# A change to a kernel

A Trainium2 kernel in raw Bass. Each change is traced through the code before it is run; then its result is given, and at the end why.

## The inputs

From the reference program:

~~~python
D_MODEL = 1024
BATCH = 1
SEQ = 1024
DEPTH = 2
GRID_W = 64
CTX_LEN = 256
Q_BLOCK = 128
ROPE_BASE = 10000.0
RMS_EPS = 1e-6
LN_EPS = 1e-5
MLA_HEADS = 8
MLA_Q_LORA = 384
MLA_KV_LORA = 256
MLA_NOPE = 64
MLA_ROPE = 32
MLA_V = 64
MLA_QK = MLA_NOPE + MLA_ROPE
MLA_SCALE = MLA_QK ** -0.5
HEAD_DIM = 64
GQA_HEADS = 8
GQA_KV_HEADS = 2
GQA_GROUP = GQA_HEADS // GQA_KV_HEADS
GQA_SCALE = HEAD_DIM ** -0.5
MIX_WIDTH = MLA_HEADS * MLA_V + GQA_HEADS * HEAD_DIM
IN_SPLITS = (MLA_Q_LORA,
             MLA_Q_LORA + MLA_KV_LORA,
             MLA_Q_LORA + MLA_KV_LORA + MLA_ROPE,
             MLA_Q_LORA + MLA_KV_LORA + MLA_ROPE + GQA_HEADS * HEAD_DIM,
             MLA_Q_LORA + MLA_KV_LORA + MLA_ROPE + (GQA_HEADS + GQA_KV_HEADS) * HEAD_DIM)
IN_COLS = MLA_Q_LORA + MLA_KV_LORA + MLA_ROPE + (GQA_HEADS + 2 * GQA_KV_HEADS) * HEAD_DIM
N_GROUPS = 4
EXPERTS_PER_GROUP = 8
N_EXPERTS = N_GROUPS * EXPERTS_PER_GROUP
TOP_K = 2
D_FF_EXPERT = 512
MOE_BLOCK = 128
def setup_inputs(seed: int = 0) -> dict:
    key = jax.random.key(seed)
    ks = jax.random.split(key, 26)
    f32 = jnp.float32
    L, D = DEPTH, D_MODEL
    def nrm(k, shape, scale):
        return jax.random.normal(k, shape, f32) * scale
    return {
        "x": nrm(ks[0], (BATCH, SEQ, D), 1.0),
        "c": nrm(ks[1], (BATCH, D), 1.0),
        "ctx": nrm(ks[2], (BATCH, CTX_LEN, D), 1.0),
        "c_ctx": nrm(ks[3], (D,), 1.0),
        "w_ada": nrm(ks[4], (L, D, 6 * D), D ** -0.5),
        "b_ada": nrm(ks[5], (L, 6 * D), 0.02),
        "w_in": nrm(ks[6], (L, D, IN_COLS), D ** -0.5),
        "g_q_a": 1.0 + nrm(ks[7], (L, MLA_Q_LORA), 0.02),
        "w_q_b": nrm(ks[8], (L, MLA_Q_LORA, MLA_HEADS * MLA_QK), MLA_Q_LORA ** -0.5),
        "g_kv_a": 1.0 + nrm(ks[9], (L, MLA_KV_LORA), 0.02),
        "w_kv_b": nrm(ks[10], (L, MLA_KV_LORA, MLA_HEADS * (MLA_NOPE + MLA_V)), MLA_KV_LORA ** -0.5),
        "g_gqa_q": 1.0 + nrm(ks[11], (L, HEAD_DIM), 0.02),
        "g_gqa_k": 1.0 + nrm(ks[12], (L, HEAD_DIM), 0.02),
        "w_o": nrm(ks[13], (L, MIX_WIDTH, D), MIX_WIDTH ** -0.5 * BETA),
        "ln1_g": 1.0 + nrm(ks[14], (L, D), 0.02),
        "ln1_b": nrm(ks[15], (L, D), 0.02),
        "w_router_grp": nrm(ks[16], (L, D, N_GROUPS), D ** -0.5),
        "b_router_grp": nrm(ks[17], (L, N_GROUPS), 0.01),
        "w_router_exp": nrm(ks[18], (L, D, N_EXPERTS), D ** -0.5),
        "b_router_exp": nrm(ks[19], (L, N_EXPERTS), 0.01),
        "w_gate": nrm(ks[20], (L, N_EXPERTS, D, D_FF_EXPERT), D ** -0.5),
        "w_up": nrm(ks[21], (L, N_EXPERTS, D, D_FF_EXPERT), D ** -0.5),
        "w_down": nrm(ks[22], (L, N_EXPERTS, D_FF_EXPERT, D), D_FF_EXPERT ** -0.5 * BETA),
        "ln2_g": 1.0 + nrm(ks[23], (L, D), 0.02),
        "ln2_b": nrm(ks[24], (L, D), 0.02),
    }
def setup_inputs(seed=0):
    import zlib
    import numpy as np
    out = dict(_drawn_inputs(seed))
    spreads = {}
    factors = {'ctx': 4.284,
     'g_q_a': 8.0,
     'g_kv_a': 8.0,
     'g_gqa_q': 8.0,
     'g_gqa_k': 8.0,
     'b_router_grp': 8.0,
     'b_router_exp': 6.266}
    for name, (base, spread) in spreads.items():
        noise = np.random.default_rng([zlib.crc32(name.encode()), seed]).standard_normal(out[name].shape)
        drawn = base * np.exp(spread * noise) if base else spread * noise
        out[name] = __import__('jax').numpy.asarray(drawn.astype(out[name].dtype))
    for name, factor in factors.items():
        out[name] = (out[name] * factor).astype(out[name].dtype)
    return out
~~~

## The kernel

This version passes the check below. Parts that the changes do not touch are left out, as marked.

~~~python
import numpy as np
import concourse.bass as bass
from concourse import mybir
from contextlib import ExitStack, contextmanager
F32 = mybir.dt.float32
I32 = mybir.dt.int32
F32R = mybir.dt.float32r
ALU = mybir.AluOpType
ACT = mybir.ActivationFunctionType
AX = mybir.AxisListType
P = 128
D = 1024
SEQ = 1024
CTX = 256
DEPTH = 2
KC = D // P
CT = CTX // P
LT = SEQ // P
NT = CT + LT
# ... lines 20 to 23 left out
H_MLA, QLORA, KVLORA, NOPE, ROPE, VD = 8, 384, 256, 64, 32, 64
QK = NOPE + ROPE
MLA_SCALE = QK ** -0.5
H_GQA, H_KV, HD = 8, 2, 64
GQA_SCALE = HD ** -0.5
HEADS = H_MLA + H_GQA
# ... lines 30 to 43 left out
        self.eng, self.sem, self.base, self.n = eng, sem, 0, 0
# ... lines 45 to 66 left out
        new_semaphore = cx.enter_context(semaphores(nc))
# ... lines 68 to 81 left out
        block = cx.enter_context(nc.Block())
# ... lines 83 to 98 left out
        def _(act):
            act.dma_start(ccol[:, 0, :], A["c_ctx"].rearrange("(p a) -> p a", a=KC)).then_inc(small, 16)
            act.dma_start(ccol[:, 1, :], A["c"][0].rearrange("(p a) -> p a", a=KC)).then_inc(small, 16)
            act.dma_start(brow[:, :], A["b_ada"].rearrange("l n -> (l n)").partition_broadcast(2)).then_inc(small, 16)
            act.dma_start(S["x_s"][0:CTX, :], A["ctx"][0]).then_inc(copied, 16)
            act.dma_start(S["x_s"][CTX:CTX + SEQ, :], A["x"][0]).then_inc(copied, 16)
            act.wait_ge(small, 49)
            nc.scalar.activation(scol[:, :, :].rearrange("p a s -> p s a"), ccol[:, :, :], ACT.Silu).then_inc(silu_done, 1)
            act.wait_ge(copied, 33)
# ... lines 108 to 123 left out
        def _(dve):
            dve.wait_ge(small, 49)
            for layer in range(DEPTH):
                with dve.Fori(0, per) as i:
                    for u in range(BUF):
                        dve.wait_ge(mm_done, (i + layer * per) * BUF + u + 2)
                        cols = bass.ds((i * BUF + u) * NW + layer * 6 * D, NW)
                        nc.vector.tensor_tensor(row[:, cols], ps[0:2, u, :], brow[:, cols], ALU.add).then_inc(evac, 1)
def projections(nc, A, S, C, layer):
    last_layer = layer == DEPTH - 1
    ZW = Z_ALL // 3
    with ExitStack() as cx:
        new_semaphore = cx.enter_context(semaphores(nc))
        def sb(name, shape, dt=F32):
            return cx.enter_context(nc.sbuf_tensor(f"{name}{layer}", shape, dt))
        def sem(name, start=1):
            return new_semaphore(f"{name}{layer}", start)
# ... lines 141 to 172 left out
        tp = [cx.enter_context(nc.psum_tensor(f"tp{b}_{layer}", [P, 4, P], F32)) for b in range(2)]
# ... lines 174 to 177 left out
        t_full, freed, hi_done = sem("t_full"), [sem("freed0"), sem("freed1")], sem("hi_done")
# ... lines 179 to 184 left out
        block = cx.enter_context(nc.Block())
# ... lines 186 to 245 left out
        def _(act):
# ... lines 247 to 269 left out
            def part_b1(t, g):
# ... lines 271 to 278 left out
                kv = up[:, 2, :].rearrange("p (h d) -> p h d", h=4)
# ... lines 280 to 312 left out
        def _(dve):
            ch = Chain(dve, dve_step)
            def turn(dst, src, heads, half, table, tile):
# ... lines 316 to 336 left out
            def part_b1(t, g):
# ... lines 338 to 345 left out
                kv = up[:, 0, :].rearrange("p (h d) -> p h d", h=4)
# ... lines 347 to 410 left out
        def _(pe):
            ident = C["ident"]
            def bank_free(b, n):
                pe.wait_ge(freed[b], n + 1)
            def part_x(t, taken):
                pe.wait_ge(x_loaded, 16 * (t + 1) + 1)
                for b in range(2):
# ... lines 418 to 420 left out
                    ins.then_inc(t_full, 1)
            def groups(jobs, taken, between=None):
                for n, job in enumerate(jobs):
# ... lines 424 to 427 left out
                    ins.then_inc(t_full, 1)
# ... lines 429 to 466 left out
            def part_heads(t, taken, between=None):
# ... lines 468 to 471 left out
                kk = gk2[:, :, :, :, :].bitcast(F32).rearrange("p a h b d -> p (a h b d)")
                groups([[(k_tok[:, h, :], QK) for h in range(4)], [(k_tok[:, h, :], QK) for h in range(4, 8)],
                           [(q_tok[:, h, :], QK) for h in range(4)], [(q_tok[:, h, :], QK) for h in range(4, 8)],
                           [(gg[:, bass.ts(j, P)], P) for j in range(4)], [(gg[:, bass.ts(j, P)], P) for j in range(4, 8)],
                           [(kk[:, bass.ts(j, P)], P) for j in range(2)], [(kk[:, bass.ts(j, P)], P) for j in range(2, 4)]], taken, between)
# ... lines 477 to 481 left out
            with pe.Fori(1, NT) as t:
                taken = 1 + 6 * (t - 1)
                part_x(t, taken)
                part_z(t, 0, taken)
                part_b1(t - 1, taken + 1)
                part_up(t - 1, taken + 1)
                part_z(t, 1)
                part_heads(t - 1, taken + 2, lambda k: part_z(t, 2, chunks=[k]))
            taken = 1 + 6 * (NT - 1)
# ... lines 491 to 723 stand in the diff
    dve.wait_ge(ch.sem, ch.base + ch.n + 1)
    nc.vector.memset(filler, 0.0)
    rstd = rs_wait(nc.vector.bn_aggr(mv[:, :], stats[:, :, :]))
    ch.link(nc.vector.tensor_scalar(u[:, :], u[:, :], mv[:, 0:1], rstd, ALU.subtract, ALU.mult))
    ch.link(nc.vector.tensor_tensor(u[:, :], u[:, :], gain, ALU.mult))
    return nc.vector.tensor_tensor(out, u[:, :], bias, ALU.add)
def pool_rstd(nc, pool, C, mv, veps, rstd, mv_ready, eps_done, rstd_ready, t):
    pool.wait_ge(mv_ready, t + 2)
    nc.gpsimd.tensor_tensor(veps[:, :], mv[:, 1:2], C["eps"][:, 15:16], ALU.add).then_inc(eps_done, 1)
    pool.wait_ge(eps_done, t + 2)
    nc.gpsimd.tensor_tensor(rstd[:, :], veps[:, :], C["mhalf"][:, 0:1], ALU.pow).then_inc(rstd_ready, 1)
def mix_and_route(nc, A, S, C, LG, layer, stream):
    first, end = (0, CT) if stream == 0 else (CT, NT)
    n_tiles = end - first
    NR = NGRP + NE
    name = f"{'ctx' if stream == 0 else 'lat'}{layer}"
    with ExitStack() as cx:
        new_semaphore = cx.enter_context(semaphores(nc))
        def sb(n, shape):
            return cx.enter_context(nc.sbuf_tensor(f"mr_{n}_{name}", shape, F32))
        def sem(n, start=1):
            return new_semaphore(f"mr_{n}_{name}", start)
# ... lines 746 to 749 left out
        ot = sb("ot", [P, KC, P])
# ... lines 751 to 761 left out
        tp = [cx.enter_context(nc.psum_tensor(f"mr_tp{b}_{name}", [P, 4, P], F32)) for b in range(2)]
        mp = cx.enter_context(nc.psum_tensor(f"mr_mp_{name}", [P, D], F32))
        rp = cx.enter_context(nc.psum_tensor(f"mr_rp_{name}", [P, 512], F32))
        w_loaded, v_loaded, o_loaded, x_loaded = sem("w_loaded"), sem("v_loaded", 0), sem("o_loaded"), sem("x_loaded")
        t_full, t_act, t_dve = sem("t_full"), sem("t_act"), sem("t_dve")
        o_taken = sem("o_taken")
        mix_full, r_full, steps = sem("mix_full"), sem("r_full"), sem("steps")
        mv_ready, eps_done, rstd_ready = sem("mv_ready"), sem("eps_done"), sem("rstd_ready")
        x1_ready, h_ready, out_stored = sem("x1_ready"), sem("h_ready"), sem("out_stored")
        block = cx.enter_context(nc.Block())
        STEPS = 9
# ... lines 773 to 775 left out
        def _(sp):
            def load(t):
                sp.dma_start(ot[:, :, :], S["o_s"][bass.ds(t + first, 1)].rearrange("a p c n -> p (a c) n")).then_inc(o_loaded, 16)
            load(0)
            sp.dma_start(w_o[:, :, :], A["w_o"][layer].rearrange("(a p) n -> p a n", p=P)).then_inc(w_loaded, 16)
            with sp.Fori(1, n_tiles) as t:
                sp.wait_ge(o_taken, t + 1)
                load(t)
        @block.gpsimd
        def _(pool):
            for n, part in enumerate((2, 3, 4)):
                c0 = layer * 6 * D + part * D
                pool.dma_start(bc[:, n, :], S["ada"][stream, c0:c0 + D].partition_broadcast(P)).then_inc(v_loaded, 16)
            pool.dma_start(bc[:, 3, :], A["ln1_g"][layer].partition_broadcast(P)).then_inc(v_loaded, 16)
            pool.dma_start(bc[:, 4, :], A["ln1_b"][layer].partition_broadcast(P)).then_inc(v_loaded, 16)
            pool.dma_start(w_r[:, :, 0:NGRP], A["w_router_grp"][layer].rearrange("(a p) n -> p a n", p=P)).then_inc(v_loaded, 16)
            pool.dma_start(w_r[:, :, NGRP:NR], A["w_router_exp"][layer].rearrange("(a p) n -> p a n", p=P)).then_inc(v_loaded, 16)
            pool.dma_start(b_r[:, 0:NGRP], A["b_router_grp"][layer].partition_broadcast(P)).then_inc(v_loaded, 16)
            pool.dma_start(b_r[:, NGRP:NR], A["b_router_exp"][layer].partition_broadcast(P)).then_inc(v_loaded, 16)
# ... lines 795 to 797 left out
        def _(act):
# ... lines 799 to 807 left out
            def store(t):
                act.wait_ge(x1_ready, t + 2)
                act.dma_start(row(S["x_s"], t), x1[:, :]).then_inc(out_stored, 16)
                act.wait_ge(h_ready, t + 2)
                act.dma_start(row(S["h_s"], t), h[:, :]).then_inc(out_stored, 16)
# ... lines 813 to 829 left out
                        ins = nc.tensor.transpose(tp[b][:, k, :], src[:, bass.ts(4 * b + k, P)], C["ident"][:, :])
# ... lines 831 to 897 left out
def routing(nc, S, C, R, layer):
    t0 = 0 if layer < DEPTH - 1 else CT
# ... lines 900 to 902 left out
    with ExitStack() as cx:
        new_semaphore = cx.enter_context(semaphores(nc))
        def sb(n, shape, dt=F32):
            return cx.enter_context(nc.sbuf_tensor(f"rt_{n}{layer}", shape, dt))
        def sem(n, start=1):
            return new_semaphore(f"rt_{n}{layer}", start)
# ... lines 909 to 937 left out
        block = cx.enter_context(nc.Block())
        LG = R["lg"][:, t0:NT, :]
        @block.sync
        def _(sp):
            for k, tile in T.items():
                sp.dma_start(tile[(slice(None),) * len(tile.shape)], C["dram"][k]).then_inc(tables, 16)
            sp.dma_start(h[:, :, :], S["h_s"][t0 * P:NT * P, :].rearrange("(t p) n -> p t n", p=P)).then_inc(h_loaded, 16)
        @block.scalar
        def _(act):
            act.wait_ge(shifted, 2)
            nc.scalar.activation(ex[:, :, :], ex[:, :, :], ACT.Exp).then_inc(exps, 1)
            act.wait_ge(shifted, 3)
            nc.scalar.activation(e2[:, :], e2[:, :], ACT.Exp).then_inc(exps, 1)
        @block.tensor
        def _(pe):
            pe.wait_ge(cnt_ready, 2)
            for j in range(nt):
                for i in range(j):
                    nc.tensor.matmul(pp[:, j * NE:(j + 1) * NE], C["ones"][:, :], cnt[:, i, :], start=(i == 0), stop=False)
                nc.tensor.matmul(pp[:, j * NE:(j + 1) * NE], C["tri"][:, :], cnt[:, j, :], start=(j == 0), stop=True)
            for i in range(nt):
                ins = nc.tensor.matmul(tt[:, 0:NE], C["ones"][:, :], cnt[:, i, :], start=(i == 0), stop=(i == nt - 1))
            ins.then_inc(prefix_done, 1)
# ... lines 961 to 1024 left out
        def _(pool):
            pool.wait_ge(h_loaded, 17)
            for k in range(TOPK):
                pool.wait_ge(idx_ready, k + 2)
                for t in range(nt):
                    pool.indirect_dma_start(S["xb"][:, :], bass.IndirectOffsetOnAxis(R["idx"][:, k, t:t + 1], 0),
                                            h[:, t, :], None, bounds_check=S["xb"].shape[0] - 1).then_inc(scattered, 16)
            pool.wait_ge(scattered, 16 * TOPK * nt)
def experts(nc, A, S, C, R, layer):
    nb = n_blocks(NT if layer < DEPTH - 1 else LT)
    turns = (nb + 1) // 2
    FC = FF // P
    with ExitStack() as cx:
        new_semaphore = cx.enter_context(semaphores(nc))
        def sb(n, shape):
            return cx.enter_context(nc.sbuf_tensor(f"ex_{n}{layer}", shape, F32))
        def sem(n, start=1):
            return new_semaphore(f"ex_{n}{layer}", start)
# ... lines 1043 to 1056 left out
        g_loaded, u_loaded, d_loaded = ([sem(f"{n}_loaded{u}") for u in range(2)] for n in "gud")
# ... lines 1058 to 1062 left out
        block = cx.enter_context(nc.Block())
# ... lines 1064 to 1081 left out
        def _(pool):
            n = filled(pool)
            rows = S["xb"].rearrange("(b p) n -> b p n", p=P)
# ... lines 1085 to 1107 left out
                        ins = nc.tensor.transpose(tx[k][:, c, :], xb[:, u, bass.ts(4 * k + c, P)], C["ident"][:, :])
# ... lines 1109 to 1131 left out
                            ins = nc.tensor.transpose(th[:, c, :], hm[:, bass.ts(c, P)], C["ident"][:, :])
# ... lines 1133 to 1181 left out
def combine(nc, A, S, C, R, layer, out):
    last = layer == DEPTH - 1
    t0 = CT if last else 0
    nt = NT - t0
    with ExitStack() as cx:
        new_semaphore = cx.enter_context(semaphores(nc))
        def sb(n, shape):
            return cx.enter_context(nc.sbuf_tensor(f"cb_{n}{layer}", shape, F32))
        def sem(n, start=1):
            return new_semaphore(f"cb_{n}{layer}", start)
# ... lines 1192 to 1204 left out
        block = cx.enter_context(nc.Block())
        STEPS = 7
        @block.gpsimd
        def _(pool):
            for t in range(nt):
                for k in range(TOPK):
                    pool.indirect_dma_start(y[k][:, t, :], None, S["xb"][:, :],
                                            bass.IndirectOffsetOnAxis(R["idx"][:, k, t:t + 1], 0),
                                            bounds_check=S["xb"].shape[0] - 1).then_inc(gathered[t], 16)
            for t in range(nt):
                pool_rstd(nc, pool, C, mv, veps, rstd, mv_ready, eps_done, rstd_ready, t)
        @block.sync
        def _(sp):
# ... lines 1218 to 1223 left out
            dst = (out[0] if last else S["x_s"]).rearrange("(t p) n -> t p n", p=P)
            with sp.Fori(0, nt) as t:
# ... lines 1226 to 1228 left out
                sp.dma_start(dst[bass.ds(t, 1)].rearrange("a p n -> p (a n)"), x2[:, :]).then_inc(out_stored, 16)
            sp.wait_ge(out_stored, 16 * nt + 1)
        @block.vector
        def _(dve):
            ch = Chain(dve, steps)
            dve.wait_ge(w_loaded, 65)
            for gate, first, n in ((0, 0, CT), (1, CT, LT)):
                if last and gate == 0:
                    continue
                done = 0 if last else first
                for i in range(n):
# ... lines 1240 to 1249 left out
                    nc.vector.scalar_tensor_tensor(u[:, :], xt[:, :], ALPHA, u[:, :], ALU.mult, ALU.add).then_inc(x_used, 1)
# ... lines 1251 to 1260 left out
def backbone(nc, A, consts, out, stop=None):
    S = {}
    def dram(name, shape):
        S[name] = nc.dram_tensor(name, shape, F32, kind="Internal").ap()
# ... lines 1265 to 1272 left out
    dram("v_s", [NT * P, (H_MLA + H_KV) * VD])
    dram("xb", [(NBP + 3) * P, D])
    with ExitStack() as cx:
        C = {k: cx.enter_context(nc.sbuf_tensor(f"c_{k}", list(consts[k].shape), F32)) for k in CONSTS}
        C["dram"] = consts
        C["xb_zeroed"] = cx.enter_context(nc.semaphore("xb_zeroed"))
        R = {"lg": cx.enter_context(nc.sbuf_tensor("logits", [P, NT, NGRP + NE], F32)),
             "wt": cx.enter_context(nc.sbuf_tensor("weights", [P, TOPK, NT], F32)),
             "idx": cx.enter_context(nc.sbuf_tensor("slots", [P, TOPK, NT], I32)),
             "blk": cx.enter_context(nc.sbuf_tensor("blocks", [P, NB + 3], I32))}
        loaded = cx.enter_context(nc.semaphore("consts_loaded"))
        with nc.Block() as block:
            @block.sync
            def _(sp):
                for k in CONSTS:
                    n = len(consts[k].shape)
                    at = (slice(None),) * n
                    sp.dma_start(C[k][at], consts[k]).then_inc(loaded, 16)
                sp.wait_ge(loaded, 16 * len(CONSTS))
        modulation(nc, A, S)
        if stop == "ada":
            return S
        for layer in range(DEPTH):
            with nc.sbuf_tensor(f"zeros{layer}", [P, D if layer == 0 else 8], F32) as zeros:
                C["zeros"] = zeros
# ... lines 1298 to 1314 stand in the diff
                mix_and_route(nc, A, S, C, R["lg"], layer, 0)
            mix_and_route(nc, A, S, C, R["lg"], layer, 1)
            if stop == "mix":
                return S
            routing(nc, S, C, R, layer)
            if stop == "route":
                return S
            experts(nc, A, S, C, R, layer)
# ... lines 1323 to 1326 left out
_INS = ["x", "c", "ctx", "c_ctx", "w_ada", "b_ada", "w_in", "g_q_a", "w_q_b", "g_kv_a", "w_kv_b", "g_gqa_q", "g_gqa_k",
        "w_o", "ln1_g", "ln1_b", "w_router_grp", "b_router_grp", "w_router_exp", "b_router_exp",
        "w_gate", "w_up", "w_down", "ln2_g", "ln2_b"]
def constants():
    f = np.float32
    i = np.arange(P)
    c = {"ident": np.eye(P, dtype=f), "tri": (i[:, None] < i[None, :]).astype(f), "ones": np.ones((P, P), f),
# ... lines 1334 to 1336 left out
    def all_rows(v):
        return np.ascontiguousarray(np.broadcast_to(np.asarray(v, f), (P,) + np.shape(v)))
# ... lines 1339 to 1345 left out
    for name, dim in (("rope_mla", ROPE), ("rope_gqa", HD)):
        half = dim // 2
# ... lines 1348 to 1374 left out
~~~

## The check

Each version is built for the chip and then run in the instruction-level simulator with its race detector on. The run must end, and the outputs must be finite and agree with the reference within bounds. A version can fail by a data race, a semaphore race, a deadlock, NaN or inf, wrong values, a read of memory that it has not written, or a refusal by the build. The simulator fills memory that was never written with NaN and refuses most reads of bytes that still belong to an earlier tile.

## Change 1, to the kernel above

~~~diff
--- before.py
+++ after.py
@@ -491,233 +491,357 @@
             part_b1(NT - 1, taken)
             part_up(NT - 1, taken)
             part_heads(NT - 1, taken + 1)
-def load_keys_values(nc, S, KV, sp):
-    for j in range(H_MLA // 2):
-        for n in range(2):
-            sp.dma_start(KV["k_mla"][n][:, 2 * j:2 * j + 2, :].bitcast(F32),
-                         S["k_mla"][n, :, 2 * j:2 * j + 2, :]).then_inc(KV["k_loaded"][j], 16)
-        if j == 0:
-            sp.dma_start(KV["v"][:, :, :], S["v_s"].rearrange("(t p) n -> p t n", p=P)).then_inc(KV["v_loaded"], 16)
-    sp.dma_start(KV["k_gqa"][:, :, :].bitcast(F32), S["k_gqa"]).then_inc(KV["k_loaded"][H_MLA // 2], 16)
-def attention(nc, S, C, KV, layer, tiles, kb, name):
-    first, last_tile = tiles
-    turns = (last_tile - first) // 2
-    UNITS, STEPS = HEADS // 2, 2 * HEADS
-    GRP = [(0, 4), (4, 7), (7, 10)] if kb == 10 else [(0, kb)]
-    assert GRP[-1][1] == kb
-    NG = len(GRP)
-    PIECES = [(a, min(a + 512, kb * P)) for a in range(0, kb * P, 512)]
-    SHARE = [range(kb * i // 4, kb * (i + 1) // 4) for i in range(4)]
+def attention(nc, S, C, layer):
+    G0 = H_MLA // 2
+    first_layer = layer < DEPTH - 1
+    U = []
+    for pair in range(HEADS // 2):
+        if first_layer:
+            U.append((pair, 0, CT, CT))
+        for half in range(2):
+            U.append((pair, CT + half * LT // 2, LT // 2, NT))
+    LATENT = [u for u in range(len(U)) if U[u][3] == NT]
+    AT = [sum(unit[3] for unit in U[:u]) for u in range(len(U) + 1)]
+    PT, QR = 6, 5
+    SC = [(0, 512), (512, 1024), (1024, 1280)]
+    def place(u):
+        return U[u] + (U[u][2] * P,)
+    def ahead(u, k):
+        if U[u][3] != NT:
+            return []
+        n = LATENT.index(u)
+        if k < 6 and n + 1 < len(LATENT):
+            return [(LATENT[n + 1], k + 2)] + ([(u + 1, k - 2)] if k >= 2 and U[u + 1][3] == CT else [])
+        if k >= 8 and n + 2 < len(LATENT):
+            return [(LATENT[n + 2], k - 8)]
+        return []
+    def turned(u, k):
+        if U[u][3] != NT:
+            return []
+        n = LATENT.index(u)
+        if k == 6 and n + 1 < len(LATENT):
+            return ([u + 1] if U[u + 1][3] == CT else []) + [LATENT[n + 1]]
+        return []
+    early = [0, 1] if first_layer else [0]
+    begun = [(v, s) for v in early for s in range(2 * U[v][2])] + [(LATENT[1], s) for s in range(2)]
+    turns = list(early)
+    for u in range(len(U)):
+        for k in range(U[u][3]):
+            begun += ahead(u, k)
+            turns += turned(u, k)
+    A_NO = {vs: n for n, vs in enumerate(begun)}
+    T_NO = {v: n for n, v in enumerate(turns)}
+    assert len(A_NO) == len(begun) == sum(2 * unit[2] for unit in U) and len(T_NO) == len(U)
+    def rows_set(u):
+        return 16 * sum(2 * U[w][2] for w in range(u % QR, u + 1, QR))
+    def first_values(u):
+        return 4 if u and U[u - 1][3] != NT else 3
     with ExitStack() as cx:
         new_semaphore = cx.enter_context(semaphores(nc))
         def sb(n, shape, dt=F32):
-            return cx.enter_context(nc.sbuf_tensor(f"{n}_{name}{layer}", shape, dt))
-        def sem(n, start=1):
-            return new_semaphore(f"{n}_{name}{layer}", start)
-        qm = [sb(f"qm{n}", [QK, 2, H_MLA, P], F32R) for n in range(2)]
-        qg = sb("qg", [P, 2, H_GQA, P], F32R)
-        pr = sb("pr", [P, 2, kb * P])
-        pt = sb("pt", [P, 2, kb, 2, 2 * P])
-        nmax = sb("nmax", [P, 2])
-        rsum = sb("rsum", [P, 8])
-        rinv = sb("rinv", [P, 4])
-        diag = sb("diag", [P, 4, P])
-        ot = sb("ot", [P, 2, P])
-        sc = cx.enter_context(nc.psum_tensor(f"sc_{name}{layer}", [P, 2, 1536], F32))
-        tp = cx.enter_context(nc.psum_tensor(f"tp_{name}{layer}", [P, 4, P], F32))
-        op = cx.enter_context(nc.psum_tensor(f"op_{name}{layer}", [P, 2, 2 * P], F32))
-        qm_loaded, qg_loaded, o_stored, o_left = sem("qm_loaded"), sem("qg_loaded"), sem("o_stored", 0), sem("o_left")
-        s_full, max_done, exp_done = sem("s_full"), sem("max_done"), sem("exp_done")
-        t_full, t_dve, t_act = sem("t_full"), sem("t_dve"), sem("t_act")
-        inv_done, diag_done = sem("inv_done"), sem("diag_done")
-        v_done, r_full, r_out, o_out = sem("v_done"), sem("r_full"), sem("r_out"), sem("o_out")
-        rb = sb("rb", [P, 2 * P])
+            return cx.enter_context(nc.sbuf_tensor(f"at_{n}{layer}", shape, dt))
+        def sem(n):
+            return new_semaphore(f"at_{n}{layer}", 0)
+        km = sb("km", [P, 2, 2, 2, NT * P], F32R)
+        kg = sb("kg", [P, H_KV, NT * P], F32R)
+        kl = sb("kl", [P, H_KV, NT * P], F32R)
+        va = sb("va", [P, NT, (H_MLA + H_KV) * VD])
+        q = sb("q", [P, QR, 2, 4, 2, P], F32R)
+        pt = sb("pt", [P, PT, 2, 512])
+        acc = sb("acc", [P, 2, 2, 512])
+        raw = sb("raw", [P, 512])
+        ot = sb("ot", [P, 2, 4, P])
+        nm = sb("nm", [P, 3, 8])
+        nmT = sb("nmT", [8, 2, P], F32R)
+        rinv = sb("rinv", [P, 2, 8])
+        st = cx.enter_context(nc.psum_tensor(f"at_st{layer}", [P, 2, 2, 512], F32))
+        sc = cx.enter_context(nc.psum_tensor(f"at_sc{layer}", [P, 1536], F32))
+        op = cx.enter_context(nc.psum_tensor(f"at_op{layer}", [P, 512], F32))
+        k_loaded, g_loaded, v_loaded = [sem(f"k_loaded{s}") for s in range(2)], sem("g_loaded"), sem("v_loaded")
+        q_loaded, row_set = [sem(f"q_loaded{s}") for s in range(QR)], [sem(f"row_set{s}") for s in range(QR)]
+        ones_set, s_full, exp_done = sem("ones_set"), sem("s_full"), sem("exp_done")
+        a_full, max_done, nm_full, nm_out = sem("a_full"), sem("max_done"), sem("nm_full"), sem("nm_out")
+        v_done, acc_done, op_taken = sem("v_done"), sem("acc_done"), sem("op_taken")
+        r_full, inv_done, spread, ot_ready, o_stored = sem("r_full"), sem("inv_done"), sem("spread"), sem("ot_ready"), sem("o_stored")
         block = cx.enter_context(nc.Block())
-        N_DVE = min(NG, 2)
-        def place(n):
-            return n // 4, n % 4 // 2, n % 2
+        def sums_done(u):
+            return sum(unit[3] - 1 for unit in U[:u + 1])
         @block.sync
         def _(sp):
-            def q_rows(t, n):
-                return S["q_mla"][bass.ds(2 * t + first, 2), n].rearrange("a p h n -> p a h n")
-            def body(t):
-                if not isinstance(t, int):
-                    sp.wait_ge(s_full, STEPS * (t - 1) + 2 * H_MLA + 1)
-                for n in range(2):
-                    for a in range(2):
-                        sp.dma_start(qm[n][:, a].bitcast(F32), S["q_mla"][bass.ds(2 * t + (first + a), 1), n]
-                                     .rearrange("a p h n -> p (a h) n")).then_inc(qm_loaded, 16)
-                if not isinstance(t, int):
-                    sp.wait_ge(s_full, STEPS * t + 1)
-                for a in range(2):
-                    sp.dma_start(qg[:, a].bitcast(F32), S["q_gqa"][bass.ds(2 * t + (first + a), 1)]
-                                 .rearrange("a p h n -> p (a h) n")).then_inc(qg_loaded, 16)
-                if isinstance(t, int) and KV["fresh"]:
-                    load_keys_values(nc, S, KV, sp)
-            body(0)
-            if turns > 1:
-                with sp.Fori(1, turns) as t:
-                    body(t)
+            def load_q(u):
+                pair, t0, na, kb, nq = place(u)
+                s = u % QR
+                for x in range(2):
+                    if pair < G0:
+                        src = S["q_mla"][t0:t0 + na, x, :, 2 * pair:2 * pair + 2, :]
+                        dst = q[0:QK, s, x, 0:na]
+                    else:
+                        h = 2 * (pair - G0)
+                        rows = P if x == 0 else HD
+                        src = S["q_gqa"][t0:t0 + na, 0:rows, h:h + 2, :]
+                        dst = q[0:rows, s, x, 0:na]
+                    sp.dma_start(dst.rearrange("p a h n -> p a (h n)").bitcast(F32),
+                                 src.rearrange("a p h n -> p a (h n)")).then_inc(q_loaded[s], 16)
+            def load_k(pair):
+                for x in range(2):
+                    sp.dma_start(km[0:QK, pair % 2, x].bitcast(F32), S["k_mla"][x, :, 2 * pair:2 * pair + 2, :]).then_inc(k_loaded[pair % 2], 16)
+            def set_row(v):
+                pair, t0, na, kb, nq = place(v)
+                at, x = (QK, 0) if pair < G0 else (HD, 1)
+                sp.wait_ge(nm_out, T_NO[v] + 1)
+                for n in range(2 * na):
+                    sp.dma_start(q[at:at + 1, v % QR, x, n // 2, n % 2, :].bitcast(F32),
+                                 nmT[n:n + 1, T_NO[v] % 2, :].bitcast(F32)).then_inc(row_set[v % QR], 16)
+            def store(u):
+                pair, t0, na, kb, nq = place(u)
+                sp.wait_ge(ot_ready, u + 1)
+                sp.dma_start(S["o_s"][t0:t0 + na, :, pair, :].rearrange("a p n -> p a n"), ot[:, u % 2, 0:na, :]).then_inc(o_stored, 16)
+            load_q(0)
+            load_k(0)
+            load_q(1)
+            load_q(2)
+            sp.dma_start(va[:, :, :], S["v_s"].rearrange("(t p) n -> p t n", p=P)).then_inc(v_loaded, 16)
+            load_k(1)
+            load_q(3)
+            sp.dma_start(kg[:, :, :].bitcast(F32), S["k_gqa"][:, 0:H_KV, :]).then_inc(g_loaded, 16)
+            sp.dma_start(kl[0:HD, :, :].bitcast(F32), S["k_gqa"][0:HD, H_KV:2 * H_KV, :]).then_inc(g_loaded, 16)
+            for v in early:
+                set_row(v)
+            for u in range(len(U)):
+                pair = U[u][0]
+                if u > 0:
+                    sp.wait_ge(s_full, AT[u])
+                if u + 4 < len(U):
+                    load_q(u + 4)
+                if pair and U[u - 1][0] != pair and pair + 1 < G0:
+                    load_k(pair + 1)
+                if u > 0:
+                    store(u - 1)
+                for k in range(U[u][3]):
+                    for v in turned(u, k):
+                        set_row(v)
+            store(len(U) - 1)
+            sp.wait_ge(o_stored, 16 * len(U))
         @block.tensor
         def _(pe):
-            def scores(t, n, pieces):
-                unit, hh, a = place(n)
-                h = 2 * unit + hh
-                if pieces[0] == 0:
-                    if n % 4 == 0:
-                        if h < H_MLA:
-                            pe.wait_ge(KV["k_loaded"][unit], 33)
-                        if h == 0:
-                            pe.wait_ge(qm_loaded, 64 * (t + 1) + 1)
-                        if h == H_MLA:
-                            pe.wait_ge(KV["k_loaded"][H_MLA // 2], 17)
-                            pe.wait_ge(qg_loaded, 32 * (t + 1) + 1)
-                    pe.wait_ge(exp_done, STEPS * t + max(n - 1, 0) + 1)
-                if h < H_MLA:
-                    pairs = [(qm[x][:, a, h, :], KV["k_mla"][y][:, h, :]) for x, y in ((0, 0), (0, 1), (1, 0))]
+            def begin(v, s):
+                pair, t0, na, kb, nq = place(v)
+                a, h, n = s // 2, s % 2, A_NO[v, s]
+                if s == 0:
+                    pe.wait_ge(q_loaded[v % QR], 32 * (v // QR + 1))
+                    if pair < G0:
+                        pe.wait_ge(k_loaded[pair % 2], 32 * (pair // 2 + 1))
+                    else:
+                        pe.wait_ge(g_loaded, 32)
+                if n:
+                    pe.wait_ge(max_done, n)
+                done = sum(1 for t in T_NO if A_NO[t, 2 * U[t][2] - 1] < n)
+                if done:
+                    pe.wait_ge(nm_out, done)
+                if pair < G0:
+                    qq, kk = q[0:QK, v % QR, 0, a, h, :], km[0:QK, pair % 2, 0, h, :]
                 else:
-                    g = h - H_MLA
-                    pairs = [(qg[:, a, g, :], KV["k_gqa"][:, x * H_KV + g // (H_GQA // H_KV), :]) for x in range(2)]
-                for p in pieces:
-                    lo, hi = PIECES[p]
-                    for m, (q, k) in enumerate(pairs):
-                        ins = nc.tensor.matmul(sc[:, n % 2, lo:hi], q, k[:, lo:hi], start=(m == 0), stop=(m == len(pairs) - 1))
-                if pieces[-1] == len(PIECES) - 1:
-                    ins.then_inc(s_full, 1)
-            def transposes(t, n, g):
-                if g == 0:
-                    pe.wait_ge(exp_done, STEPS * t + n + 2)
-                    pe.wait_ge(t_dve, N_DVE * (STEPS * t + n) + 1)
-                elif g == 1:
-                    pe.wait_ge(t_act, STEPS * t + n + 2)
-                else:
-                    pe.wait_ge(t_dve, N_DVE * (STEPS * t + n) + g)
-                lo, hi = GRP[g]
-                for k in range(lo, hi):
-                    ins = nc.tensor.transpose(tp[:, k - lo, :], pr[:, n % 2, k * P:(k + 1) * P], C["ident"][:, :])
-                ins.then_inc(t_full, 1)
-            def values(t, unit, blocks):
-                if 0 in blocks:
-                    if unit == 0:
-                        pe.wait_ge(KV["v_loaded"], 17)
-                    pe.wait_ge(t_dve, N_DVE * (STEPS * t + 4 * unit + 4) + 1)
-                    if NG == 3:
-                        pe.wait_ge(t_act, STEPS * t + 4 * unit + 5)
-                    pe.wait_ge(o_out, UNITS * t + unit + 1)
-                for k in blocks:
-                    for hh in range(2):
-                        h = 2 * unit + hh
-                        col = h if h < H_MLA else H_MLA + (h - H_MLA) // (H_GQA // H_KV)
-                        ins = nc.tensor.matmul(op[VD * hh:VD * hh + VD, 0, :], KV["v"][:, k, col * VD:(col + 1) * VD],
-                                               pt[:, unit % 2, k, hh, :], start=(k == 0), stop=(k == kb - 1))
-                if kb - 1 in blocks:
-                    ins.then_inc(v_done, 1)
-            def sums(t, unit):
-                pe.wait_ge(diag_done, UNITS * t + unit + 2)
-                for a in range(2):
-                    for hh in range(2):
-                        ins = nc.tensor.matmul(op[VD * hh:VD * hh + VD, 1, a * P:(a + 1) * P], C["ones"][:, 0:VD],
-                                               diag[:, 2 * hh + a, :], start=True, stop=True)
+                    qq, kk = q[0:HD, v % QR, 0, a, h, :], kg[0:HD, (pair - G0) // 2, :]
+                for lo, hi in SC:
+                    if lo < kb * P:
+                        hi = min(hi, kb * P)
+                        ins = nc.tensor.matmul(sc[:, lo:hi], qq, kk[:, lo:hi], start=True, stop=True)
+                ins.then_inc(a_full, 1)
+            def turn(v):
+                na = U[v][2]
+                pe.wait_ge(max_done, A_NO[v, 2 * na - 1] + 1)
+                if T_NO[v]:
+                    pe.wait_ge(nm_out, T_NO[v])
+                nc.tensor.transpose(sc[0:2 * na, 1280:1408], nm[:, v % 3, 0:2 * na], C["ident"][:, :]).then_inc(nm_full, 1)
+            def scores(u, k):
+                pair, t0, na, kb, nq = place(u)
+                s, j = u % QR, AT[u] + k
+                if k == 0:
+                    pe.wait_ge(row_set[s], rows_set(u))
+                if j >= 2:
+                    pe.wait_ge(exp_done, j - 1)
+                keys = slice(k * P, (k + 1) * P)
+                for h in range(2):
+                    if pair < G0:
+                        K = km[:, pair % 2, :, h, keys]
+                        passes = [(K[0:QK + 1, 0], q[0:QK + 1, s, 0, 0:na, h, :]), (K[0:QK, 0], q[0:QK, s, 1, 0:na, h, :]),
+                                  (K[0:QK, 1], q[0:QK, s, 0, 0:na, h, :])]
+                    else:
+                        kv = (pair - G0) // 2
+                        passes = [(kg[:, kv, keys], q[:, s, 0, 0:na, h, :]), (kl[0:HD + 1, kv, keys], q[0:HD + 1, s, 1, 0:na, h, :])]
+                    for m, (kk, qq) in enumerate(passes):
+                        ins = nc.tensor.matmul(st[:, j % 2, h, 0:nq], kk, qq, start=(m == 0), stop=(m == len(passes) - 1))
+                ins.then_inc(s_full, 1)
+            def values(u, k):
+                pair, t0, na, kb, nq = place(u)
+                j = AT[u] + k
+                if j == 0:
+                    pe.wait_ge(v_loaded, 16)
+                if k == 0 and u > 0:
+                    pe.wait_ge(ot_ready, u)
+                pe.wait_ge(exp_done, j + 1)
+                for h in range(2):
+                    col = 2 * pair + h if pair < G0 else H_MLA + (pair - G0) // 2
+                    ins = nc.tensor.matmul(op[VD * h:VD * h + VD, 0:nq], va[:, k, col * VD:(col + 1) * VD],
+                                           pt[:, j % PT, h, 0:nq], start=(k == 0), stop=(k == kb - 1))
+                ins.then_inc(v_done, 1)
+            def sums(u):
+                na = U[u][2]
+                pe.wait_ge(acc_done, sums_done(u))
+                pe.wait_ge(op_taken, u + 1)
+                for a in range(na):
+                    for h in range(2):
+                        ins = nc.tensor.matmul(op[:, 2 * (2 * a + h):2 * (2 * a + h) + 2], acc[:, u % 2, h, a * P:(a + 1) * P],
+                                               C["ones"][:, 0:2], start=True, stop=True)
                 ins.then_inc(r_full, 1)
-            with pe.Fori(0, turns) as t:
-                every = list(range(len(PIECES)))
-                scores(t, 0, every)
-                scores(t, 1, every)
-                for n in range(STEPS):
-                    for i in range(3):
-                        if i < NG:
-                            transposes(t, n, i)
-                        if n + 2 < STEPS and i < len(PIECES):
-                            scores(t, n + 2, [i])
-                    if n >= 4:
-                        if SHARE[n % 4]:
-                            values(t, n // 4 - 1, SHARE[n % 4])
-                        if n % 4 == 3:
-                            sums(t, n // 4 - 1)
-                values(t, UNITS - 1, range(kb))
-                sums(t, UNITS - 1)
+            def broadcast(u):
+                na = U[u][2]
+                pe.wait_ge(inv_done, u + 1)
+                for a in range(na):
+                    for h in range(2):
+                        ins = nc.tensor.matmul(op[VD * h:VD * h + VD, a * P:(a + 1) * P],
+                                               rinv[:, u % 2, 2 * a + h:2 * a + h + 1].to_broadcast([P, VD]),
+                                               C["ident"][:, :], start=True, stop=True)
+                ins.then_inc(spread, 1)
+            pe.wait_ge(ones_set, 3)
+            for v in early:
+                for s in range(2 * U[v][2]):
+                    begin(v, s)
+                turn(v)
+            for s in range(2):
+                begin(LATENT[1], s)
+            for u in range(len(U)):
+                kb = U[u][3]
+                f = first_values(u)
+                for k in range(kb):
+                    scores(u, k)
+                    for v in turned(u, k):
+                        turn(v)
+                    for v, s in ahead(u, k):
+                        begin(v, s)
+                    if k == 0 and u > 0 and f == 3:
+                        for i in range(U[u - 1][3] - (1 if first_values(u - 1) == 3 else 2), U[u - 1][3]):
+                            values(u - 1, i)
+                    if f == 4:
+                        if k == 0 and u > 1:
+                            broadcast(u - 2)
+                        if k == 1:
+                            for i in range(CT):
+                                values(u - 1, i)
+                        if k == 2:
+                            sums(u - 1)
+                        if k == 3:
+                            broadcast(u - 1)
+                    elif u > 0:
+                        if k == 1:
+                            sums(u - 1)
+                        if k == 2:
+                            broadcast(u - 1)
+                    if k == f:
+                        for i in range(f):
+                            values(u, i)
+                    if k > f and (k - f) % 2 == 0:
+                        values(u, k - 2)
+                        values(u, k - 1)
+            u = len(U) - 1
+            for i in range(U[u][3] - 1, U[u][3]):
+                values(u, i)
+            sums(u)
+            broadcast(u)
         @block.scalar
         def _(act):
-            def exponential(t, n):
-                act.wait_ge(max_done, STEPS * t + n + 2)
-                act.wait_ge(t_full, NG * (STEPS * t + max(n - 1, 0)) + 1)
-                act.wait_ge(inv_done, STEPS * t + max(n - 7, 0) + 1)
-                nc.scalar.activation(pr[:, n % 2, :], sc[:, n % 2, 0:kb * P], ACT.Exp, bias=nmax[:, n % 2:n % 2 + 1],
-                                     accum_out=rsum[:, n % 8:n % 8 + 1]).then_inc(exp_done, 1)
-            def spread(t, unit):
-                act.wait_ge(r_full, UNITS * t + unit + 2)
-                act.wait_ge(o_out, UNITS * t + unit + 1)
-                nc.scalar.activation(rb[:, :], op[:, 1, :], ACT.Copy).then_inc(r_out, 1)
-            with act.Fori(0, turns) as t:
-                exponential(t, 0)
-                for n in range(STEPS):
-                    if NG == 3:
-                        unit, hh, a = place(n)
-                        act.wait_ge(t_full, NG * (STEPS * t + n) + 2)
-                        act.wait_ge(v_done, UNITS * t + max(unit - 1, 0) + 1)
-                        lo, hi = GRP[0]
-                        nc.scalar.activation(pt[:, unit % 2, lo:hi, hh, a * P:(a + 1) * P], tp[:, 0:hi - lo, :],
-                                             ACT.Copy).then_inc(t_act, 1)
-                    if n + 1 < STEPS:
-                        exponential(t, n + 1)
-                    if n % 4 == 0 and n >= 8:
-                        spread(t, n // 4 - 2)
-                for unit in (UNITS - 2, UNITS - 1):
-                    spread(t, unit)
+            def exponential(u, k):
+                nq = U[u][2] * P
+                j = AT[u] + k
+                act.wait_ge(s_full, j + 1)
+                if j >= PT:
+                    act.wait_ge(v_done, j - PT + 1)
+                    w = max(i for i in range(len(U)) if AT[i] <= j - PT)
+                    act.wait_ge(acc_done, sums_done(w - 1) + max(j - PT - AT[w], 1))
+                nc.scalar.activation(pt[:, j % PT, :, 0:nq], st[:, j % 2, :, 0:nq], ACT.Exp).then_inc(exp_done, 1)
+            def take_values(u):
+                nq = U[u][2] * P
+                act.wait_ge(v_done, AT[u + 1])
+                if u > 0:
+                    act.wait_ge(ot_ready, u)
+                nc.scalar.activation(raw[:, 0:nq], op[:, 0:nq], ACT.Copy).then_inc(op_taken, 1)
+            def take_row(v):
+                na, n = U[v][2], T_NO[v]
+                act.wait_ge(nm_full, n + 1)
+                if n >= 2:
+                    w = turns[n - 2]
+                    act.wait_ge(row_set[w % QR], rows_set(w))
+                nc.scalar.activation(nmT[0:2 * na, n % 2, :], sc[0:2 * na, 1280:1408], ACT.Copy).then_inc(nm_out, 1)
+            ones = C["ones"][:, 0:1]
+            for s in range(2):
+                nc.scalar.activation(km[QK:QK + 1, s, 0].rearrange("p h n -> p (h n)"),
+                                     ones[QK:QK + 1, :].to_broadcast([1, 2 * NT * P]), ACT.Copy).then_inc(ones_set, 1)
+            nc.scalar.activation(kl[HD:HD + 1, :, :].rearrange("p h n -> p (h n)"),
+                                 ones[HD:HD + 1, :].to_broadcast([1, H_KV * NT * P]), ACT.Copy).then_inc(ones_set, 1)
+            for v in early:
+                take_row(v)
+            for u in range(len(U)):
+                f = first_values(u)
+                for k in range(U[u][3]):
+                    exponential(u, k)
+                    if k == 0 and u > 0 and f == 3:
+                        take_values(u - 1)
+                    if k == 1 and f == 4:
+                        take_values(u - 1)
+                    for v in turned(u, k):
+                        take_row(v)
+            take_values(len(U) - 1)
         @block.vector
         def _(dve):
-            def maximum(t, n):
-                dve.wait_ge(s_full, STEPS * t + n + 2)
-                dve.wait_ge(exp_done, STEPS * t + max(n - 1, 0) + 1)
-                nc.vector.tensor_reduce(nmax[:, n % 2:n % 2 + 1], sc[:, n % 2, 0:kb * P], AX.X, ALU.max,
-                                        negate=True).then_inc(max_done, 1)
-            def take(t, n, g):
-                unit, hh, a = place(n)
-                dve.wait_ge(t_full, NG * (STEPS * t + n) + g + 2)
-                dve.wait_ge(v_done, UNITS * t + max(unit - 1, 0) + 1)
-                lo, hi = GRP[g]
-                nc.vector.tensor_copy(pt[:, unit % 2, lo:hi, hh, a * P:(a + 1) * P], tp[:, 0:hi - lo, :]).then_inc(t_dve, 1)
-            def diagonals(t, unit):
-                dve.wait_ge(exp_done, STEPS * t + 4 * unit + 5)
-                for i in range(4):
-                    c = (4 * unit + i) % 8
-                    nc.vector.reciprocal(rinv[:, i:i + 1], rsum[:, c:c + 1]).then_inc(inv_done, 1)
-                dve.wait_ge(inv_done, STEPS * t + 4 * unit + 5)
-                dve.wait_ge(r_full, UNITS * t + unit + 1)
-                for i in range(4):
-                    ins = nc.vector.tensor_scalar(diag[:, i, :], C["ident"][:, :], rinv[:, i:i + 1], None, ALU.mult)
-                ins.then_inc(diag_done, 1)
-            def output(t, unit):
-                dve.wait_ge(v_done, UNITS * t + unit + 2)
-                dve.wait_ge(r_out, UNITS * t + unit + 2)
-                dve.wait_ge(o_left, UNITS * t + unit + 1)
-                nc.vector.tensor_tensor(ot[:, :, :], op[:, 0, :].rearrange("p (a n) -> p a n", a=2),
-                                        rb[:, :].rearrange("p (a n) -> p a n", a=2), ALU.mult).then_inc(o_out, 1)
-            with dve.Fori(0, turns) as t:
-                maximum(t, 0)
-                for n in range(STEPS):
-                    if n + 1 < STEPS:
-                        maximum(t, n + 1)
-                    take(t, n, 1 if NG == 3 else 0)
-                    if n % 4 == 0 and n >= 8:
-                        output(t, n // 4 - 2)
-                    if NG == 3:
-                        take(t, n, 2)
-                    if n % 4 == 2 and n >= 4:
-                        diagonals(t, n // 4 - 1)
-                output(t, UNITS - 2)
-                diagonals(t, UNITS - 1)
-                output(t, UNITS - 1)
-        @block.gpsimd
-        def _(pool):
-            with pool.Fori(0, turns) as t:
-                for unit in range(UNITS):
-                    pool.wait_ge(o_out, UNITS * t + unit + 2)
-                    for a in range(2):
-                        pool.dma_start(S["o_s"][bass.ds(2 * t + (first + a), 1), :, unit, :].rearrange("a p n -> p (a n)"),
-                                       ot[:, a, :]).then_inc(o_stored, 16)
-                    pool.wait_ge(o_stored, 32 * (UNITS * t + unit + 1))
-                    pool.sem_inc(o_left, 1)
+            def maximum(v, s):
+                kb = U[v][3]
+                dve.wait_ge(a_full, A_NO[v, s] + 1)
+                nc.vector.tensor_reduce(nm[:, v % 3, s:s + 1], sc[:, 0:kb * P], AX.X, ALU.max, negate=True).then_inc(max_done, 1)
+            def accumulate(u, k):
+                nq = U[u][2] * P
+                j = AT[u] + k
+                out = acc[:, u % 2, :, 0:nq]
+                dve.wait_ge(exp_done, j + 1)
+                if k == 1:
+                    if u >= 2:
+                        dve.wait_ge(r_full, u - 1)
+                    before = pt[:, (j - 1) % PT, :, 0:nq]
+                else:
+                    dve.wait_ge(acc_done, sums_done(u - 1) + k - 1)
+                    before = out
+                nc.vector.tensor_tensor(out, before, pt[:, j % PT, :, 0:nq], ALU.add).then_inc(acc_done, 1)
+            def invert(u):
+                na = U[u][2]
+                dve.wait_ge(r_full, u + 1)
+                nc.vector.reciprocal(rinv[:, u % 2, 0:2 * na], op[:, 0:4 * na].rearrange("p (s x) -> p s x", x=2)[:, :, 0]).then_inc(inv_done, 1)
+            def output(u):
+                nq = U[u][2] * P
+                dve.wait_ge(spread, u + 1)
+                if u >= 2:
+                    dve.wait_ge(o_stored, 16 * (u - 1))
+                nc.vector.tensor_tensor(ot[:, u % 2, 0:U[u][2], :].rearrange("p a n -> p (a n)"), raw[:, 0:nq], op[:, 0:nq],
+                                        ALU.mult).then_inc(ot_ready, 1)
+            for v, s in begun[:A_NO[LATENT[1], 1] + 1]:
+                maximum(v, s)
+            for u in range(len(U)):
+                f = first_values(u)
+                for k in range(U[u][3]):
+                    for v, s in ahead(u, k):
+                        maximum(v, s)
+                    if f == 4:
+                        if k == 0 and u > 1:
+                            output(u - 2)
+                        if k == 3:
+                            output(u - 1)
+                    elif u > 0 and k == 2:
+                        output(u - 1)
+                    if k > 0:
+                        accumulate(u, k)
+                    if u > 0 and k == (2 if f == 4 else 1):
+                        invert(u - 1)
+            u = len(U) - 1
+            invert(u)
+            output(u)
 def norm_steps(nc, dve, ch, u, stats, mv, rs_wait, gain, bias, out, filler):
     for n in range(2):
         ch.step(nc.vector.bn_stats(stats[:, n, :], u[:, n * 512:(n + 1) * 512]))
@@ -1298,17 +1422,7 @@
                 projections(nc, A, S, C, layer)
             if stop == "proj":
                 return S
-            with ExitStack() as kx:
-                new_semaphore = kx.enter_context(semaphores(nc))
-                KV = {"k_mla": [kx.enter_context(nc.sbuf_tensor(f"k_mla{n}_{layer}", [QK, H_MLA, NT * P], F32R)) for n in range(2)],
-                      "k_gqa": kx.enter_context(nc.sbuf_tensor(f"k_gqa{layer}", [P, 2 * H_KV, NT * P], F32R)),
-                      "v": kx.enter_context(nc.sbuf_tensor(f"v_all{layer}", [P, NT, (H_MLA + H_KV) * VD], F32)),
-                      "k_loaded": [new_semaphore(f"k_loaded{j}_{layer}") for j in range(H_MLA // 2 + 1)],
-                      "v_loaded": new_semaphore(f"v_loaded{layer}"), "fresh": True}
-                if layer < DEPTH - 1:
-                    attention(nc, S, C, KV, layer, (0, CT), CT, "ctx")
-                    KV["fresh"] = False
-                attention(nc, S, C, KV, layer, (CT, NT), NT, "lat")
+            attention(nc, S, C, layer)
             if stop == "attn":
                 return S
             if layer < DEPTH - 1:
~~~

### Trace

1. Hunks, in order.
 - `load_keys_values` and its KV semaphores are removed.
 - `attention` is rewritten. It adds the unit list `U`, the schedules `ahead`/`turned`, and the numberings `A_NO`/`T_NO`. SBUF: km, kg, kl, va, q (5 slots), pt (6), acc, raw, ot, nm (3), nmT (2), rinv. PSUM: st, sc, op. All semaphores are new and start at 0.
 - Sync: q, k and v loads, `set_row`, `store`.
 - PE: `begin`, `turn`, `scores`, `values`, `sums`, `broadcast`.
 - ACT: exponentials, `take_values`, `take_row`, ones rows.
 - DVE: maxima, accumulation, inversion, output.
 - GpSimd no longer stores.
 - `backbone` calls `attention` once per layer.

2. Space. In bytes per partition: km 40960, kg and kl 20480, va 25600, q 40960, pt 24576, acc 8192, raw 2048, ot 4096, nmT 1024, small ones about 200. The sum is about 168 KB. The constants are partly left out, but the printed ones plus zeros (4096) and logits (1440) leave tens of KB under the 208 KiB. PSUM: st has 4 banks, sc 3, op 1, which is exactly 8.

3. Unit list for layer 0, with CT=2, LT=8, NT=10. U[0]=(0,0,2,2), U[1]=(0,2,4,10), U[2]=(0,6,4,10), U[3]=(1,0,2,2), U[4]=(1,2,4,10), and so on. LATENT = 1,2,4,5,7,... AT = 0,2,12,22,24,...

4. New rows. ACT fills km row 96 and kl row 64 with ones; the starts 96 and 64 are quadrant starts. PE reads them only after `pe.wait_ge(ones_set, 3)`. The K loads write rows 0:96 of km and 0:64 of kl, so they are disjoint from the ones rows. Is q row 96 (the negated maximum) written before `q[0:QK + 1, s, 0, ...]` is read? `pe.wait_ge(row_set[s], rows_set(u))` closes it: for u=0 it asks 64, which is four DMAs of 16.

5. q slot reuse. `load_q(u + 4)` writes slot (u-1)%5 after `sp.wait_ge(s_full, AT[u])`, meaning all scores of unit u-1 have finished. For u=1, load_q(5) waits for 2, and unit 0 has two score steps. Closed.

6. Prologue on PE. Begins (0,0..3) take n=0..3, turn(0), begins (1,0..7) take n=4..11, turn(1), begins (2,0),(2,1) take n=12,13. For n=4, `done` counts the t whose last begin is below 4, namely t=0, so the wait is nm_out 1, and turn(0) is already issued. For n=12, done=2, and both turns are issued. DVE runs `begun[:14]` to match. ACT takes rows 0 and 1. Consistent.

7. Bank 2 of sc holds both columns 1024:1280 and the transpose at 1280:1408. Does a transpose meet DVE's read? `turn` waits on the unit's last max_done. Does a begin meet ACT's read? `begin` waits on nm_out. In the prologue both guards hold.

8. Unit 1 (f=4).
 - k=0: scores j=2 needs exp_done 1.
 - k=1: values(0,0..1). ACT's take_values(0) waits v_done 2.
 - k=2: sums(0) waits acc_done 1 and op_taken 1. DVE then inverts after r_full 1.
 - k=3: broadcast(0) waits inv_done 1. DVE's output(0) gives ot_ready 1.
 - k=4: values(1,0..3) waits ot_ready 1 and exp_done up to 6; exponential j=5 needs s_full 6, already issued.
 - k=0..5: begins (2,2)..(2,7). k=6: turn(2), with take_row(2) waiting row_set[0] at 64. k=8,9: begins (4,0),(4,1), whose done=3 is met by turns 0,1,2.
 The op bank passes PE, ACT, PE, DVE, PE, DVE, each under a semaphore.

9. pt reuse. Exponential j=6 waits v_done 1 and acc_done at least sums_done(-1)+max(0,1)=1. Slot 0 (j=0) has been read by values(0,0) and accumulate(0,1). Closed.

10. Unit 2: n=1 in LATENT, LATENT[2]=4, and U[3] is a context unit. `ahead(2, k)` for k<6 is `[(4, k + 2)]`, plus `[(3, k - 2)]` when k≥2.
 - k=0: (4,2). k=1: (4,3).
 - k=2: (4,4),(3,0). k=3: (4,5),(3,1). k=4: (4,6),(3,2).
 - k=5: (4,7),(3,3).
 So A_NO[4,7] is one less than A_NO[3,3]. Numbers: 0..3, 4..11, 12..19 for unit 2, 20,21 for (4,0),(4,1), 22,23, then 24..31, with (4,7)=30 and (3,3)=31. `turned(2, 6)` gives [3, 4], so T_NO[3]=3 and T_NO[4]=4.

11. Does begin(3,3) ask for a turn not yet made? `done = sum(1 for t in T_NO if A_NO[t, 2 * U[t][2] - 1] < n)` with n=31: t=0 (3), t=1 (11), t=2 (19), t=4 (30). Unit 3's own last is 31, not below. So done=4 and PE executes `pe.wait_ge(nm_out, 4)`.

12. Who raises nm_out to 4? Only `take_row` increments it. Rows 0, 1 and 2 give 3. The fourth is take_row(3), which waits `act.wait_ge(nm_full, 4)`. That comes from turn(3), issued by PE at u=2, k=6, behind begin(3,3) at k=5 on the same PE stream. PE therefore waits on its own later instruction. The start value is 0, so no spare count exists.

13. Could the step before already block? begin(3,2) has n=29, below 30, so done=3 and it is met. begin(4,7) has n=30 and done=3, met. The first block is begin(3,3). DVE then stops on a_full 32, ACT runs out of s_full at the next score step, and SP waits at set_row(3).

14. Is the path there otherwise clean? At u=2, k=0, values(1,8..9) follow; take_values(1) waits v_done 12. k=1 sums(1), k=2 broadcast(1), output(1), then k=3 values(2,0..2) needs ot_ready 2. All are issued earlier on PE. nm slots: unit 4 uses 4%3=1 after unit 1's row left (nm_out≥3), and unit 3 uses slot 0 after unit 0's. No overlap.

15. Layer 1 has no context units, so this wait shape does not arise there, but layer 0 runs first. The assertion on lengths only checks that each pair appears once, so it does not reject the order.

16. Weighing. The cyclic wait in layer 0 is independent of timing: nm_out stands at 3 while PE asks for 4, and the producer sits behind it. No race or unwritten read was found ahead of it. The residual doubt is a build refusal of some operand form, such as the zero-step stationary operand. The forecast is a deadlock.

Verdict before the run: it deadlocks (chance of passing: 3 in 100).

### Result

The version deadlocked.

~~~text
DeadlockException: Deadlock detected!
simulate(): machine quiescent with 36 timeline(s) still parked — deadlock:
  core 0 I-1412: parked on SemWait { wait: SyncWait { sync_type: semaphore, id: 122, ant_name: Some("at_nm_out0"), wait_mode: sem_ge_imm, wait_value: Some(4), wait_reg: None }, receive_overhead_ns: 0 }
  core 0 I-2040: parked on SemWait { wait: SyncWait { sync_type: semaphore, id: 122, ant_name: Some("at_nm_out0"), wait_mode: sem_ge_imm, wait_value: Some(4), wait_reg: None }, receive_overhead_ns: 29 }
  core 0 I-4630: parked on SemWait { wait: SyncWait { sync_type: semaphore, id: 117, ant_name: Some("at_s_full0"), wait_mode: sem_ge_imm, wait_value: Some(19), wait_reg: None }, receive_overhead_ns: 4 }
  core 0 I-5502: parked on SemWait { wait: SyncWait { sync_type: semaphore, id: 119, ant_name: Some("at_a_full0"), wait_mode: sem_ge_imm, wait_value: Some(32), wait_reg: None }, receive_overhead_ns: 7 }
[cut]
~~~

## Trying a fix

Steps 11 and 12: PE's park on at_nm_out0 for 4 is begin(3,3); DVE's on at_a_full0 for 32 follows. `done` must count turns already issued; reordering `ahead` only moves the block. Separately, the stores share `o_stored`, and `output` waits for a partial count of it; as a precaution the patch gives each `ot` slot its own semaphore.

~~~diff
--- before.py
+++ after.py
@@ -563,5 +563,6 @@
         a_full, max_done, nm_full, nm_out = sem("a_full"), sem("max_done"), sem("nm_full"), sem("nm_out")
         v_done, acc_done, op_taken = sem("v_done"), sem("acc_done"), sem("op_taken")
-        r_full, inv_done, spread, ot_ready, o_stored = sem("r_full"), sem("inv_done"), sem("spread"), sem("ot_ready"), sem("o_stored")
+        r_full, inv_done, spread, ot_ready = sem("r_full"), sem("inv_done"), sem("spread"), sem("ot_ready")
+        o_stored = [sem(f"o_stored{s}") for s in range(2)]
         block = cx.enter_context(nc.Block())
         def sums_done(u):
@@ -596,5 +597,5 @@
                 pair, t0, na, kb, nq = place(u)
                 sp.wait_ge(ot_ready, u + 1)
-                sp.dma_start(S["o_s"][t0:t0 + na, :, pair, :].rearrange("a p n -> p a n"), ot[:, u % 2, 0:na, :]).then_inc(o_stored, 16)
+                sp.dma_start(S["o_s"][t0:t0 + na, :, pair, :].rearrange("a p n -> p a n"), ot[:, u % 2, 0:na, :]).then_inc(o_stored[u % 2], 16)
             load_q(0)
             load_k(0)
@@ -622,7 +623,9 @@
                         set_row(v)
             store(len(U) - 1)
-            sp.wait_ge(o_stored, 16 * len(U))
+            for s in range(2):
+                sp.wait_ge(o_stored[s], 16 * len(range(s, len(U), 2)))
         @block.tensor
         def _(pe):
+            issued = []
             def begin(v, s):
                 pair, t0, na, kb, nq = place(v)
@@ -636,7 +639,6 @@
                 if n:
                     pe.wait_ge(max_done, n)
-                done = sum(1 for t in T_NO if A_NO[t, 2 * U[t][2] - 1] < n)
-                if done:
-                    pe.wait_ge(nm_out, done)
+                if issued:
+                    pe.wait_ge(nm_out, len(issued))
                 if pair < G0:
                     qq, kk = q[0:QK, v % QR, 0, a, h, :], km[0:QK, pair % 2, 0, h, :]
@@ -654,4 +656,5 @@
                     pe.wait_ge(nm_out, T_NO[v])
                 nc.tensor.transpose(sc[0:2 * na, 1280:1408], nm[:, v % 3, 0:2 * na], C["ident"][:, :]).then_inc(nm_full, 1)
+                issued.append(v)
             def scores(u, k):
                 pair, t0, na, kb, nq = place(u)
@@ -819,5 +822,5 @@
                 dve.wait_ge(spread, u + 1)
                 if u >= 2:
-                    dve.wait_ge(o_stored, 16 * (u - 1))
+                    dve.wait_ge(o_stored[u % 2], 16 * (u // 2))
                 nc.vector.tensor_tensor(ot[:, u % 2, 0:U[u][2], :].rearrange("p a n -> p (a n)"), raw[:, 0:nq], op[:, 0:nq],
                                         ALU.mult).then_inc(ot_ready, 1)
~~~

At begin(3,3) `issued` holds three turns, so the wait is 3. The next begin comes after turn(3) and turn(4) and asks 5, which keeps bank 2 guarded. Per slot, `output(u)` asks for u // 2 stores, and the slot's next store follows that wait through `ot_ready`. One semaphore is added. The main risk is a race or wrong value later in the units, which the deadlock kept from running. Chance of passing: 77 in 100.

The patched version passed the check.

The pass confirms the `begin` count: a cure that keeps every issued turn's wait before `sc` is rewritten and gives up no overlap. No chip run was made. The `o_stored` split was not tested alone, and no message named that semaphore. Keeping the `done` expression and issuing turn(4) before begin(3,3), with `turns` in that order and ACT's take_row(4) ahead of its exponential(2,6), would also meet the wait; that was not run.

## Why change 1 failed

A wait at the head of an in-order stream cannot be met by a later instruction of that stream. The rule follows from the code and the message. Before the change the negated maximum went from DVE to ACT as `bias=nmax[...]`, so PE had no transpose of the maximum to wait for. A chip would hang too, since the cycle depends on no timing. For `o_stored` the rule is the Trainium skill's page on DMA: two DMAs in flight on one semaphore can fill a partial count between them. No run showed that here.

The trace in hindsight. The forecast was right, and steps 10 to 12 decided it; recounted against the code, their numbers hold. Step 13's stops on DVE and SP agree with the message. The stall settles the doubt in step 16 about a build refusal, because the simulator ran the program. Step 14 is supported as far as the stall, and the patched version then ran past it to the end. It says nothing of `o_stored` with one semaphore, which that version no longer has. Step 2's claim of room under 208 KiB leaned partly on left-out constants.

To carry over. When a wait's count is computed from a schedule table, check for each interleaved unit that every instruction of the waiting engine's own stream on which a counted increment depends comes before the wait, not merely that the inputs of that instruction have been issued.
